# A change to a kernel

A Trainium2 kernel in Tile for eight cores. Each change is traced through the code before it is run; then its result is given, and at the end why.

## The inputs

From the reference program:

~~~python
D_MODEL = 1024
BATCH = 1
SEQ = 512
DEPTH = 1
DILATED_GROUPS = ((128, 1), (512, 4), (2048, 16))
N_ATT_GROUPS = 3
ATT_HEADS_PER_GROUP = 4
ATT_HEAD_DIM = 128
ATT_WIDTH = N_ATT_GROUPS * ATT_HEADS_PER_GROUP * ATT_HEAD_DIM
ATT_OUT_WIDTH = ATT_HEADS_PER_GROUP * ATT_HEAD_DIM
ATT_Q_BLOCK = 128
ROPE_THETA = 500000.0
ROPE_DIMS = ATT_HEAD_DIM // 4
MLSTM_HEADS = 4
MLSTM_WIDTH = D_MODEL
MLSTM_HEAD_DIM = MLSTM_WIDTH // MLSTM_HEADS
MLSTM_CHUNK = 64
CONV_WIDTH = 4
D_FF = ((8 * D_MODEL // 3 + 127) // 128) * 128
RMS_EPS = 1e-6
COL_SIZES = (ATT_WIDTH, ATT_WIDTH, ATT_WIDTH, 2 * MLSTM_WIDTH, MLSTM_WIDTH, MLSTM_WIDTH,
             MLSTM_HEADS, MLSTM_HEADS, D_MODEL, D_MODEL)
IN_WIDTH = 3 * ATT_WIDTH + 4 * MLSTM_WIDTH + 2 * MLSTM_HEADS + 2 * D_MODEL
kernel_name = 'hybrid_dilated_attn_mlstm_macaron_block'
_drawn_inputs = setup_float32
def setup_float32(seed: int = 0) -> dict:
    key = jax.random.key(0)
    ks = jax.random.split(key, 24)
    f32 = jnp.float32
    def dense(k, fan_in, shape):
        return jax.random.normal(k, (DEPTH,) + shape, f32) * (fan_in ** -0.5)
    def gain(k, n):
        return 1.0 + 0.05 * jax.random.normal(k, (DEPTH, n), f32)
    return {
        'x': jax.random.normal(ks[0], (BATCH, SEQ, D_MODEL), f32),
        'ffn1_pre_g': gain(ks[1], D_MODEL),
        'ffn1_w_gate': dense(ks[2], D_MODEL, (D_MODEL, D_FF)),
        'ffn1_w_up': dense(ks[3], D_MODEL, (D_MODEL, D_FF)),
        'ffn1_w_down': dense(ks[4], D_FF, (D_FF, D_MODEL)),
        'ffn1_post_g': gain(ks[5], D_MODEL),
        'mix_pre_g': gain(ks[6], D_MODEL),
        'w_in': dense(ks[7], D_MODEL, (D_MODEL, IN_WIDTH)),
        'conv_w': dense(ks[8], CONV_WIDTH, (CONV_WIDTH, 2 * MLSTM_WIDTH)),
        'conv_b': 0.01 * jax.random.normal(ks[9], (DEPTH, 2 * MLSTM_WIDTH), f32),
        'mlstm_i_bias': 0.1 * jax.random.normal(ks[10], (DEPTH, MLSTM_HEADS), f32),
        'mlstm_f_bias': jnp.linspace(3.0, 6.0, MLSTM_HEADS, dtype=f32)[None, :]
                        + 0.1 * jax.random.normal(ks[11], (DEPTH, MLSTM_HEADS), f32),
        'mlstm_head_g': gain(ks[12], MLSTM_WIDTH),
        'w_att_branch': dense(ks[13], ATT_OUT_WIDTH, (ATT_OUT_WIDTH, D_MODEL)),
        'w_mlstm_branch': dense(ks[14], MLSTM_WIDTH, (MLSTM_WIDTH, D_MODEL)),
        'w_out': dense(ks[15], D_MODEL, (D_MODEL, D_MODEL)),
        'mix_post_g': gain(ks[16], D_MODEL),
        'ffn2_pre_g': gain(ks[17], D_MODEL),
        'ffn2_w_gate': dense(ks[18], D_MODEL, (D_MODEL, D_FF)),
        'ffn2_w_up': dense(ks[19], D_MODEL, (D_MODEL, D_FF)),
        'ffn2_w_down': dense(ks[20], D_FF, (D_FF, D_MODEL)),
        'ffn2_post_g': gain(ks[21], D_MODEL),
    }
def setup_float32(seed=0):
    import zlib
    import numpy as np
    out = dict(_drawn_inputs(seed))
    spreads = {}
    factors = {'conv_b': 8.0, 'mlstm_i_bias': 200.0, 'ffn2_post_g': 3.476}
    for name, (base, spread) in spreads.items():
        noise = np.random.default_rng([zlib.crc32(name.encode()), seed]).standard_normal(out[name].shape)
        drawn = base * np.exp(spread * noise) if base else spread * noise
        out[name] = __import__('jax').numpy.asarray(drawn.astype(out[name].dtype))
    for name, factor in factors.items():
        out[name] = (out[name] * factor).astype(out[name].dtype)
    return out
def setup_inputs():
    return {k: jnp.asarray(v).astype(jnp.bfloat16) for k, v in setup_float32(0).items()}
~~~

## The kernel

This version passes the check below.

~~~python
import math
import numpy as np
import ml_dtypes
import concourse.bass as bass
from concourse import mybir
BF = mybir.dt.bfloat16
F32 = mybir.dt.float32
I32 = mybir.dt.int32
AF = mybir.ActivationFunctionType
OP = mybir.AluOpType
AX = mybir.AxisListType
RG = [list(range(8))]
EPS = 1e-6
W8 = ("core_a", "core_b", "hbm")
HT = 256
NEG = -1e9
C2 = 0.140625
def input_shard_spec():
    spec = {}
    for f in ("ffn1", "ffn2"):
        spec[f + "_w_gate"] = (None, None, W8)
        spec[f + "_w_up"] = (None, None, W8)
        spec[f + "_w_down"] = (None, W8, None)
    spec["w_att_branch"] = (None, None, W8)
    spec["w_mlstm_branch"] = (None, None, W8)
    spec["w_out"] = (None, W8, None)
    return spec
def _consts():
    p = np.arange(128)[:, None]
    ident = np.eye(128, dtype=np.float32)
    masks = []
    for width, window, dil in ((256, 128, 1), (512, 512, 4), (512, 2048, 16)):
        s_rel = np.arange(width)[None, :] - (width - 128)
        dist = p - s_rel
        ok = (dist >= 0) & (dist % dil == 0) & (dist <= window)
        masks.append(np.where(ok, 0.0, NEG))
    half = 16
    inv = 500000.0 ** (-(np.arange(half, dtype=np.float64) * 2.0 / 32))
    ang = np.arange(512)[None, :] * inv[:, None]
    cos = np.concatenate([np.cos(ang), np.cos(ang)], 0)
    sin = np.concatenate([np.sin(ang), np.sin(ang)], 0)
    rot = np.zeros((32, 32))
    for i in range(16):
        rot[16 + i, i] = -1.0
        rot[i, 16 + i] = 1.0
    cb = np.concatenate([ident] + masks, 1).astype(ml_dtypes.bfloat16)
    cr = np.concatenate([cos, sin, rot], 1).astype(ml_dtypes.bfloat16)
    big = np.where(p > np.arange(128)[None, :], 1e30, 0.0)
    cf = np.concatenate([ident, big], 1).astype(np.float32)
    return cb, cf, cr
class Weaver:
    def __init__(self):
        self.clock = 0.0
        self.done = set()
    def run(self, *streams):
        live = []
        for prio, (name, gen, deps) in enumerate(streams):
            live.append([prio, name, gen, deps, self.clock])
        while live:
            best = None
            for st in live:
                if not all(d in self.done for d in st[3]):
                    continue
                key = (max(st[4], self.clock), st[0])
                if best is None or key < best[0]:
                    best = (key, st)
            assert best is not None, [st[1] for st in live]
            st = best[1]
            self.clock = max(self.clock, st[4])
            try:
                y = next(st[2])
            except StopIteration:
                self.done.add(st[1])
                for o in live:
                    if st[1] in o[3]:
                        o[4] = max(o[4], self.clock)
                live.remove(st)
                continue
            if isinstance(y, tuple):
                st[4] = self.clock + y[1]
            else:
                self.clock += y
                st[4] = self.clock
def kernel(tc, ins, outs):
    nc = tc.nc
    out = outs[0][0]
    x = ins["x"][0]
    pid = nc.partition_id()
    par = pid % 2
    hd = pid // 2
    cb_np, cf_np, cr_np = _consts()
    cb_d = nc.inline_tensor(cb_np, name="cbconst")
    cr_d = nc.inline_tensor(cr_np, name="crconst")
    cf_d = nc.inline_tensor(cf_np, name="cfconst")
    with tc.sbuf_pool(name="wt", bufs=1) as wp, tc.sbuf_pool(name="wk", bufs=2) as kp, \
            tc.psum_pool(name="ps", bufs=8) as pp:
        def bank(shape, dt=F32):
            return pp.tile(shape, dt, name="bk", tag="bk")
        early = tc.sbuf_pool(name="early", bufs=2)
        ep = early.__enter__()
        xr = ep.tile([128, 4, 1024], BF, name="xr", bufs=1)
        cb = wp.tile([128, cb_np.shape[1]], BF, name="cb")
        cr = wp.tile([32, cr_np.shape[1]], BF, name="cr")
        cf = wp.tile([128, 256], F32, name="cf")
        gr = wp.tile([48, 128], BF, name="gr")
        g1 = wp.tile([8, 128], BF, name="g1")
        gr2 = wp.tile([18, 128], BF, name="gr2")
        cbr = wp.tile([1, 4, 128], BF, name="cbr")
        own = wp.tile([64, 1024], BF, name="own")
        ifb = wp.tile([128, 2], BF, name="ifb")
        wT = wp.tile([128, 8, 6, 128], BF, name="wT")
        wV = wp.tile([128, 8, 3, 128], BF, name="wV")
        wG = wp.tile([128, 8, 2, 128], BF, name="wG")
        wa = wp.tile([128, 4, 128], BF, name="wa")
        wm = wp.tile([128, 8, 128], BF, name="wm")
        wo = wp.tile([128, 1024], BF, name="wo")
        def vec(nm):
            return ins[nm][0].rearrange("(a c) -> a c", c=128)
        def ffn_tiles(f):
            wg = wp.tile([128, 8, 352], BF, name=f + "g", tag="wg")
            wu = wp.tile([128, 8, 352], BF, name=f + "u", tag="wu")
            wd = wp.tile([128, 3, 1024], BF, name=f + "d", tag="wd")
            return wg, wu, wd
        def load_w(f, nm, t):
            for k in (0, 4):
                nc.sync.dma_start(out=t[:, k:k + 4], in_=ins[f + nm][0].rearrange("(k p) c -> p k c", p=128)[:, k:k + 4])
        def load_dn(f, t):
            ds = ins[f + "_w_down"][0]
            nc.sync.dma_start(out=t[2][:, 0:2], in_=ds[0:256, :].rearrange("(k p) c -> p k c", p=128))
            nc.sync.dma_start(out=t[2][:96, 2], in_=ds[256:352, :])
        def gate(dst, src):
            nc.vector.tensor_copy(dst, src)
        w1 = ffn_tiles("ffn1")
        win = ins["w_in"][0].rearrange("(k p) c -> p k c", p=128)
        e1 = hd * 128 + hd * par * 128
        a_off = [0, 1536, 512, 2048, 1024, 2560]
        m_off = [4608, 4736, 5632, 5760, 7680, 7808]
        def load_x(a):
            nc.sync.dma_start(out=xr[:, a], in_=x[a * 128:(a + 1) * 128, :])
        nc.sync.dma_start(out=xr[:, 0], in_=x[0:128, :])
        nc.scalar.dma_start(out=xr[:, 1], in_=x[128:256, :])
        nc.scalar.dma_start(out=cb[:, 0:128], in_=cb_d[:, 0:128])
        nc.scalar.dma_start(out=g1[:], in_=vec("ffn1_pre_g"))
        load_w("ffn1", "_w_gate", w1[0])
        load_w("ffn1", "_w_up", w1[1])
        load_dn("ffn1", w1)
        nc.sync.dma_start(out=xr[:, 2:4], in_=x[256:512, :].rearrange("(a p) d -> p a d", p=128))
        for h in range(2):
            nc.gpsimd.dma_start(out=own[32 * h:32 * h + 32, :], in_=x[bass.ds(pid * 32 + 256 * h, 32), :])
        for i, nm in enumerate(("ffn1_pre_g", "ffn1_post_g", "mix_pre_g", "mix_post_g", "ffn2_pre_g", "ffn2_post_g")):
            nc.sync.dma_start(out=gr[8 * i:8 * i + 8, :], in_=vec(nm))
        for j in range(6):
            nc.sync.dma_start(out=wT[:, :, j], in_=win[:, :, bass.ds(e1 + par * (m_off[j] - a_off[j]) + a_off[j], 128)])
        nc.gpsimd.dma_start(out=gr2[0:2, :], in_=ins["mlstm_head_g"][0, bass.ds(hd * 256, 256)].rearrange("(a c) -> a c", c=128))
        for i in range(2):
            nc.gpsimd.dma_start(out=gr2[2 + 8 * i:10 + 8 * i, :], in_=ins["conv_w"][0, :, bass.ds(hd * 256 + 1024 * i, 256)].rearrange("j (a c) -> j a c", c=128))
        def load_V(src):
            nc.gpsimd.tensor_copy(wV[0:1, 0, 0, 0:1], src)
            for j in range(2):
                nc.sync.dma_start(out=wV[:, :, j], in_=win[:, :, bass.ds(e1 + par * (6656 + 128 * j - 3072 - 512 * j) + 3072 + 512 * j, 128)])
            for i, nm in enumerate(("mlstm_i_bias", "mlstm_f_bias")):
                nc.sync.dma_start(out=ifb[:, i:i + 1], in_=ins[nm][0:1, bass.ds(hd, 1)].to_broadcast([128, 1]))
            nc.sync.dma_start(out=cf[:], in_=cf_d[:, :])
            nc.sync.dma_start(out=wV[:, :, 2], in_=win[:, :, bass.ds(hd * 128 - hd * par * 127 + par * (8704 - 4096) + 4096, 128)])
        def load_mid(src):
            gate(cb[0:1, 128:129], src)
            nc.sync.dma_start(out=cb[:, 128:], in_=cb_d[:, 128:])
            nc.sync.dma_start(out=cr[:], in_=cr_d[:, :])
            for i in range(2):
                nc.sync.dma_start(out=cbr[0:1, 2 * i:2 * i + 2, :].rearrange("p a c -> p (a c)"), in_=ins["conv_b"][0:1, bass.ds(hd * 256 + 1024 * i, 256)])
        def load_G(src):
            nc.gpsimd.tensor_copy(wG[0:1, 0, 0, 0:1], src)
            for j in range(2):
                nc.sync.dma_start(out=wG[:, :, j], in_=win[:, :, bass.ds(pid * 128 + 8712 + 1024 * j, 128)])
            nc.sync.dma_start(out=wa[:], in_=ins["w_att_branch"][0].rearrange("(k p) c -> p k c", p=128))
        def load_F(src):
            w2 = ffn_tiles("ffn2")
            gate(wm[0:1, 0, 0:1], src)
            nc.sync.dma_start(out=wm[:], in_=ins["w_mlstm_branch"][0].rearrange("(k p) c -> p k c", p=128))
            nc.sync.dma_start(out=wo[:], in_=ins["w_out"][0])
            gate(w2[0][0:1, 0, 0:1], src)
            load_w("ffn2", "_w_gate", w2[0])
            load_w("ffn2", "_w_up", w2[1])
            load_dn("ffn2", w2)
            box["w2"] = w2
        ident = cb[:, 0:128]
        mask = [cb[:, 128:384], cb[:, 384:896], cb[:, 896:1408]]
        cosT = cr[:, 0:512]
        sinT = cr[:, 512:1024]
        rotM = cr[:, 1024:1056]
        identf = cf[:, 0:128]
        bigm = cf[:, 128:256]
        epsc = wp.tile([128, 1], F32, name="epsc")
        nc.vector.memset(epsc[:], EPS)
        ones = wp.tile([128, 128], BF, name="ones")
        nc.vector.memset(ones[:], 1.0)
        one1 = wp.tile([128, 1], F32, name="one1")
        nc.vector.memset(one1[:], 1.0)
        onesf = wp.tile([128, HT], F32, name="onesf")
        nc.vector.memset(onesf[:], 1.0)
        onesb = wp.tile([1, HT], BF, name="onesb")
        nc.vector.memset(onesb[:], 1.0)
        gT1 = wp.tile([128, 8], F32, name="gT1")
        def rsqrt(v, n, dt=F32, p=128):
            y = kp.tile([p, n], F32, name=f"rsy{n}")
            t = kp.tile([p, n], F32, name=f"rst{n}")
            o = kp.tile([p, n], dt, name=f"rso{n}")
            nc.vector.tensor_scalar(y[:].bitcast(I32), v[:].bitcast(I32), -0.5, 1597463007.0, op0=OP.mult, op1=OP.add)
            nc.vector.tensor_tensor(t[:], y[:], y[:], op=OP.mult)
            nc.vector.scalar_tensor_tensor(t[:], t[:], 0.375, v[:], op0=OP.mult, op1=OP.mult)
            nc.vector.scalar_tensor_tensor(t[:], t[:], -1.25, t[:], op0=OP.add, op1=OP.mult)
            nc.vector.scalar_tensor_tensor(o[:], t[:], 0.703125, y[:], op0=OP.add, op1=OP.mult)
            return o
        hx = ep.tile([128, 8, 512], BF, name="hx", bufs=1)
        W = Weaver()
        def pre_x(a):
            junk = ep.tile([128, 1024], BF, name="junk")
            ss = kp.tile([128, 1], F32, name="ss")
            if a % 2 == 0:
                nc.scalar.activation(junk[:], xr[:, a], AF.Square, accum_out=ss[:])
            else:
                nc.vector.scalar_tensor_tensor(junk[:], xr[:, a], 1.0, xr[:, a], op0=OP.mult, op1=OP.mult, accum_out=ss[:])
            yield ("w", 1.2)
            rt = kp.tile([128, 1], F32, name="rt")
            nc.scalar.activation(rt[:], ss[:], AF.Sqrt, bias=epsc[:], scale=1.0 / 1024)
            rr = kp.tile([128, 1], F32, name="rr")
            nc.vector.reciprocal(rr[:], rt[:])
            dx = kp.tile([128, 128], BF, name="dx")
            nc.vector.tensor_scalar(dx[:], ident, rr[:], None, op0=OP.mult)
            yield ("w", 0.8)
            yield from spread(a, dx)
        def setup_g1():
            yield ("w", 1.5)
            pg = bank([128, 8], BF)
            nc.tensor.transpose(pg[:], g1[:], cb[0:8, 0:8])
            nc.vector.tensor_copy(gT1[:], pg[:])
        def pre_x2():
            yield ("w", 3.0)
            v = kp.tile([128, 2], F32, name="ssv")
            for a in (2, 3):
                junk = ep.tile([128, 1024], BF, name="junk")
                nc.vector.scalar_tensor_tensor(junk[:], xr[:, a], 1.0, xr[:, a], op0=OP.mult, op1=OP.mult, accum_out=v[:, a - 2:a - 1])
                yield ("w", 1.2)
            nc.vector.tensor_scalar(v[:], v[:], C2 / 1024, C2 * EPS, op0=OP.mult, op1=OP.add)
            r = rsqrt(v, 2)
            yield ("w", 1.2)
            for a in (2, 3):
                dx = kp.tile([128, 128], BF, name="dx")
                nc.vector.tensor_scalar(dx[:], ident, r[:, a - 2:a - 1], None, op0=OP.mult)
                yield ("w", 0.4)
                yield from spread(a, dx)
        def spread(a, dx):
            for q in range(2):
                pt = bank([128, 4, 128])
                for j in range(4):
                    d = 4 * q + j
                    nc.tensor.matmul(pt[:, j], lhsT=xr[:, a, 128 * d:128 * d + 128], rhs=dx[:], start=True, stop=True)
                hq = hx[:, 4 * q:4 * q + 4, 128 * a:128 * a + 128]
                if q == 0:
                    nc.vector.tensor_tensor(hq, pt[:], gT1[:, 0:4].unsqueeze(2).to_broadcast([128, 4, 128]), op=OP.mult)
                else:
                    for j in range(4):
                        nc.scalar.activation(hq[:, j], pt[:, j], AF.Copy, scale=gT1[:, 4 + j:5 + j])
                yield 0.43
            yield ("w", 1.0)
        gT = wp.tile([128, 48], F32, name="gT")
        xs = [wp.tile([128, 8, 32], F32, name=f"xs{h}") for h in range(2)]
        def gcol(i):
            return gT[:, 8 * i:8 * i + 8]
        def setup_own():
            yield ("w", 9.0)
            pg = bank([128, 48], BF)
            nc.tensor.transpose(pg[:], gr[:], cb[0:48, 0:48])
            nc.vector.tensor_copy(gT[:], pg[:])
            po = bank([128, 8, 64], BF)
            for d in range(8):
                nc.tensor.transpose(po[:, d], own[:, 128 * d:128 * d + 128], cb[0:64, 0:64])
            for h in range(2):
                nc.vector.tensor_copy(xs[h][:], po[:, :, 32 * h:32 * h + 32])
            yield 0.5
        def exchange(dst, src, kind, pat, stream):
            with tc.collective(replica_groups=RG, shared_outs=[dst], sems=1, stream=stream) as cc:
                (recv,) = cc.sems
                inc = cc.remote_dma_broadcast_einops(dst, src, remote_sem=recv, **{kind: pat})
                cc.wait_inc(recv, inc, acquire=[dst])
        def a2a(nm, src, h, q):
            rcv = kp.tile([128, 8, 128], BF, name=f"{nm}{q}", tag=f"rcv{q}")
            exchange(rcv[:], src[:].rearrange("p s d f -> p s (d f)"), "rearrange", "R P S F -> S P R F", f"s{h}{q}")
            return rcv
        def srcs(nm):
            return [kp.tile([128, 8, 4, 32], BF, name=f"{nm}{q}", tag=f"src{q}") for q in range(2)]
        def evict_part(i, src, ps, sc=None):
            o = src[i // 2][:, :, 2 * (i % 2):2 * (i % 2) + 2, :].rearrange("p s d f -> p d s f")
            v = ps[:].rearrange("p d (s f) -> p d s f", f=32)
            if i % 2 == 0:
                nc.scalar.activation(o, v, AF.Copy, scale=sc or 1.0)
            elif sc:
                nc.vector.tensor_scalar(o, v, sc, None, op0=OP.mult)
            else:
                nc.vector.tensor_copy(o, v)
        MS = ((0, 128), (128, 128), (256, 96))
        def ffn(nm, h, rhs, w, box, hook=None, lat=3.5):
            wg, wu, wd = w()
            act = kp.tile([128, 3, HT], BF, name=nm + "act", tag="act")
            for m, (o, sz) in enumerate(MS):
                ps = bank([128, 2, HT])
                for j, ww in ((0, wg), (1, wu)):
                    for k in range(8):
                        nc.tensor.matmul(ps[:sz, j], lhsT=ww[:, k, o:o + sz], rhs=rhs(k), start=k == 0, stop=k == 7)
                        if k == 3 or (k == 7 and j == 0):
                            yield 0.52
                sg = kp.tile([128, HT], BF, name="sg")
                nc.scalar.activation(sg[:sz], ps[:sz, 0], AF.Silu)
                nc.vector.tensor_tensor(act[:sz, m], ps[:sz, 1], sg[:sz], op=OP.mult)
                yield 0.52
            yield ("w", 0.7)
            src = srcs(nm + "src")
            box[nm] = []
            for i in range(4):
                ps = bank([128, 2, HT])
                for j in range(2):
                    d = 2 * i + j
                    for m, (o, sz) in enumerate(MS):
                        nc.tensor.matmul(ps[:, j], lhsT=wd[:sz, m, 128 * d:128 * d + 128], rhs=act[:sz, m], start=m == 0, stop=m == 2)
                evict_part(i, src, ps)
                if i % 2 == 1:
                    box[nm].append(a2a(nm + "rcv", src[i // 2], h, i // 2))
                yield 0.8
            if hook:
                hook(box[nm][0][0:1, 0, 0:1])
            yield ("w", lat)
        def bc(ap2):
            return ap2.unsqueeze(1).to_broadcast([128, 8, 32])
        def sumsq(sq):
            ps = bank([128, 32])
            for d in range(8):
                nc.tensor.matmul(ps[:], lhsT=ones[:], rhs=sq[:, d], start=d == 0, stop=d == 7)
            v = kp.tile([128, 32], F32, name="nv")
            nc.vector.tensor_scalar(v[:], ps[:], C2 / 1024, C2 * EPS, op0=OP.mult, op1=OP.add)
            return rsqrt(v, 32)
        def total(ps, rcv):
            for q in range(2):
                for r in range(8):
                    nc.tensor.matmul(ps[:, 4 * q:4 * q + 4], lhsT=ident, rhs=rcv[q][:, r].rearrange("p (d f) -> p d f", f=32), start=r == 0, stop=r == 7)
        def post_norm(h, rcv, gi, half):
            ps = bank([128, 8, 32])
            total(ps, rcv)
            sq = kp.tile([128, 8, 32], BF, name="nsq")
            nc.scalar.activation(sq[:], ps[:], AF.Square)
            u = kp.tile([128, 8, 32], F32, name="nu")
            nc.vector.scalar_tensor_tensor(u[:], ps[:], half, gcol(gi).unsqueeze(2).to_broadcast([128, 8, 32]), op0=OP.mult, op1=OP.mult)
            yield 1.05
            yield ("w", 0.6)
            rr = sumsq(sq)
            nc.vector.tensor_tensor(u[:], u[:], bc(rr[:]), op=OP.mult)
            nc.vector.tensor_tensor(xs[h][:], xs[h][:], u[:], op=OP.add)
            yield 0.2
        def pre_norm(nm, h, gi, box, hook=None):
            sq = kp.tile([128, 8, 32], BF, name="psq")
            nc.scalar.activation(sq[:], xs[h][:], AF.Square)
            u = kp.tile([128, 8, 32], F32, name="pu")
            nc.vector.tensor_tensor(u[:], xs[h][:], gcol(gi).unsqueeze(2).to_broadcast([128, 8, 32]), op=OP.mult)
            W.done.add(nm + "psq")
            yield ("w", 2.2)
            rr = sumsq(sq)
            hl = kp.tile([128, 8, 32], BF, name=nm + "hl", tag="hl")
            nc.vector.tensor_tensor(hl[:], u[:], bc(rr[:]), op=OP.mult)
            ev = kp.tile([128, 8, 8, 32], BF, name=nm + "ev", tag="ev")
            exchange(ev[:], hl[:], "repeat", "R p d f -> S p d R f", f"s{h}")
            box[nm] = ev
            if hook:
                hook(hl[0:1, 0, 0:1])
            yield 0.2
            yield ("w", 3.8)
        box = {}
        def norm1(h, hook):
            yield from post_norm(h, box[f"f1{h}"], 1, 0.5)
            yield from pre_norm(f"m{h}", h, 2, box, hook)
        gT2 = wp.tile([128, 18], F32, name="gT2")
        hg = wp.tile([128, 2], F32, name="hg")
        dg = wp.tile([128, 16, 128], BF, name="dg")
        def setup_conv():
            yield ("w", 8.0)
            pg = bank([128, 18], BF)
            nc.tensor.transpose(pg[:], gr2[:], cb[0:18, 0:18])
            nc.vector.tensor_copy(gT2[:], pg[:])
            nc.vector.tensor_scalar(hg[:], gT2[:, 0:2], 8.0, None, op0=OP.mult)
            yield 0.1
            for i in range(4):
                for j in range(4):
                    c = 2 + 8 * (i // 2) + 2 * j + (i % 2)
                    nc.gpsimd.tensor_scalar(dg[:, 4 * i + j], ident, gT2[:, c:c + 1], None, op0=OP.mult)
                yield ("w", 1.0)
        raw = wp.tile([128, 6, 4 + 512], BF, name="raw")
        nc.vector.memset(raw[:, :, 0:4], 0.0)
        vt = wp.tile([128, 4, 384], BF, name="vt")
        iff = wp.tile([128, 4, 8], F32, name="iff")
        sgt = [wp.tile([128, 2, HT], BF, name=f"sgt{h}") for h in range(2)]
        def proj_v(h):
            ev = box[f"m{h}"]
            for b in range(2):
                ps = bank([128, 384])
                for k in range(8):
                    nc.tensor.matmul(ps[:], lhsT=ev[:, k, 4 * b:4 * b + 4, :].rearrange("p r f -> p (r f)"), rhs=wV[:, k], start=k == 0, stop=k == 7)
                    if k == 3:
                        yield 0.8
                nc.vector.tensor_copy(iff[:, 2 * h + b], ps[:, 256:264])
                nc.vector.tensor_copy(vt[:, 2 * h + b], ps[:])
                yield 0.8
        def proj_t(h):
            ev = box[f"m{h}"]
            for i in range(3):
                ps = bank([128, 2, HT])
                for j in range(2):
                    for k in range(8):
                        nc.tensor.matmul(ps[:, j], lhsT=wT[:, k, 2 * i + j], rhs=ev[:, k], start=k == 0, stop=k == 7)
                        if k == 3 or (k == 7 and j == 0):
                            yield 0.52
                o = raw[:, 2 * i:2 * i + 2, 4 + HT * h:4 + HT * h + HT]
                if i % 2 == 0:
                    nc.scalar.activation(o, ps[:], AF.Copy)
                else:
                    nc.vector.tensor_copy(o, ps[:])
                W.done.add(f"T{h}_{i}")
                yield 0.52
            yield ("w", 0.7)
        def proj_g(h):
            ev = box[f"m{h}"]
            ps = bank([128, 2, HT])
            for j in range(2):
                for k in range(8):
                    nc.tensor.matmul(ps[:, j], lhsT=wG[:, k, j], rhs=ev[:, k], start=k == 0, stop=k == 7)
                    if k == 3 or (k == 7 and j == 0):
                        yield 0.52
            nc.scalar.activation(sgt[h][:], ps[:], AF.Tanh, scale=0.5)
            yield 0.52
        mo = [wp.tile([128, 2, HT], BF, name=f"mo{h}") for h in range(2)]
        SC = 128.0 ** -0.5
        for h in range(2):
            nc.gpsimd.memset(mo[h][:, 1], 0.0)
        def rope(h, j, lat=0.0):
            sl = slice(4 + HT * h, 4 + HT * h + HT)
            cs = cosT[:, HT * h:HT * h + HT].unsqueeze(1).to_broadcast([32, 2, HT])
            sn = sinT[:, HT * h:HT * h + HT].unsqueeze(1).to_broadcast([32, 2, HT])
            rw = raw[0:32, 2 * j:2 * j + 2, sl]
            yield ("w", lat)
            t1 = kp.tile([32, 2, HT], BF, name="rt1")
            nc.vector.tensor_tensor(t1[:], rw, cs, op=OP.mult)
            ps = bank([128, 2, HT])
            nc.tensor.matmul(ps[:32], lhsT=rotM, rhs=rw, start=True, stop=True)
            t2 = kp.tile([32, 2, HT], BF, name="rt2")
            nc.vector.tensor_tensor(t2[:], ps[:32], sn, op=OP.mult)
            nc.vector.tensor_tensor(rw, t1[:], t2[:], op=OP.add)
            yield 0.27
            yield ("w", 1.2)
        def attn_block(h, b):
            yield from attn_a(h, b)
            yield from attn_b(h, b)
        soft = {}
        def attn_a(h, b):
            m3 = kp.tile([128, 3], F32, name="m3")
            l3 = wp.tile([128, 3], F32, name=f"l3_{b}", tag=f"l3{b % 2}")
            nb = kp.tile([128, 1], F32, name="nb")
            sps, info = [], []
            for g in range(3):
                b0 = max(0, b - 1) if g == 0 else 0
                n = (b + 1 - b0) * 128
                ps = bank([128, 512])
                nc.tensor.matmul(ps[:, :n], lhsT=raw[:, 2 * g, 4 + 128 * b:4 + 128 * b + 128], rhs=raw[:, 2 * g + 1, 4 + 128 * b0:4 + 128 * b0 + n], start=True, stop=False)
                w = 256 if g == 0 else 512
                nc.tensor.matmul(ps[:, :n], lhsT=ident, rhs=mask[g][:, w - n:w], start=False, stop=True)
                nc.vector.tensor_reduce(m3[:, g:g + 1], ps[:, :n], axis=AX.X, op=OP.max)
                sps.append(ps)
                info.append((b0, n))
                yield n / 512 * 0.52
            nc.vector.tensor_reduce(nb[:], m3[:], axis=AX.X, op=OP.max, negate=True)
            nc.vector.tensor_scalar(nb[:], nb[:], SC, None, op0=OP.mult)
            pr = wp.tile([128, 10, 128], BF, name=f"pr_{b}", tag=f"pr{b % 2}")
            chunks = []
            for g in range(3):
                b0, n = info[g]
                c0 = len(chunks)
                nc.scalar.activation(pr[:, c0:c0 + n // 128].rearrange("p c f -> p (c f)"), sps[g][:, :n], AF.Exp, bias=nb[:], scale=SC, accum_out=l3[:, g:g + 1])
                chunks += [(g, b0 + i) for i in range(n // 128)]
            soft[b] = pr, l3, chunks
            yield ("w", 0.8 + len(chunks) * 0.15 + 0.6)
        def attn_b(h, b):
            pr, l3, chunks = soft[b]
            rl = kp.tile([128, 1], F32, name="rl")
            nc.vector.tensor_reduce(rl[:], l3[:], axis=AX.X, op=OP.add)
            nc.vector.reciprocal(rl[:], rl[:])
            dl = kp.tile([128, 128], BF, name="dl")
            nc.vector.tensor_scalar(dl[:], ident, rl[:], None, op0=OP.mult)
            yield ("w", 0.6)
            pT = kp.tile([128, 10, 128], BF, name="pT")
            for c0 in range(0, len(chunks), 4):
                n = min(4, len(chunks) - c0)
                ps = bank([128, 4, 128])
                for i in range(n):
                    nc.tensor.matmul(ps[:, i], lhsT=pr[:, c0 + i], rhs=dl[:], start=True, stop=True)
                if (c0 // 4) % 2 == 0:
                    nc.scalar.activation(pT[:, c0:c0 + n], ps[:, :n], AF.Copy)
                else:
                    nc.vector.tensor_copy(pT[:, c0:c0 + n], ps[:, :n])
                yield n * 0.07
            yield ("w", 0.7)
            op = bank([128, 128])
            for i, (g, kb) in enumerate(chunks):
                nc.tensor.matmul(op[:], lhsT=vt[:, kb, 128 * g:128 * g + 128], rhs=pT[:, i], start=i == 0, stop=i == len(chunks) - 1)
            nc.vector.tensor_copy(mo[h][:, 0, 128 * (b - 2 * h):128 * (b - 2 * h) + 128], op[:])
            yield len(chunks) * 0.07
        qk = wp.tile([128, 4, 512], BF, name="qk")
        Fb = wp.tile([128, 512], F32, name="Fb")
        Mb = wp.tile([128, 512], F32, name="Mb")
        acol = wp.tile([128, 4], F32, name="acol")
        ml = {}
        def mconv(h):
            t0 = HT * h
            sl = slice(t0, t0 + HT)
            for i in range(2):
                ps = bank([128, 2, HT])
                for jj in range(2):
                    t = 2 * i + jj
                    nc.tensor.matmul(ps[:, jj], lhsT=cbr[0:1, t], rhs=onesb[:], start=True, stop=False)
                    for j in range(4):
                        nc.tensor.matmul(ps[:, jj], lhsT=dg[:, 4 * t + j], rhs=raw[:, t, 1 + t0 + j:1 + t0 + j + HT], start=False, stop=j == 3)
                th = kp.tile([128, 2, HT], F32, name="th", bufs=1)
                nc.scalar.activation(th[:], ps[:], AF.Tanh, scale=0.5)
                nc.vector.scalar_tensor_tensor(qk[:, 2 * i:2 * i + 2, sl], th[:], 1.0, ps[:], op0=OP.add, op1=OP.mult)
                yield 1.3
            yield ("w", 1.4)
        def mgate_a(h):
            gi = wp.tile([128, 2], F32, name=f"gi{h}")
            nc.vector.tensor_scalar(gi[:], iff[:, 2 * h:2 * h + 2, 0], ifb[:, 0:1], None, op0=OP.add)
            gf = wp.tile([128, 2], F32, name=f"gf{h}")
            nc.vector.tensor_scalar(gf[:], iff[:, 2 * h:2 * h + 2, 4], ifb[:, 1:2], None, op0=OP.add)
            ab = wp.tile([128, 2], F32, name=f"ab{h}")
            nc.scalar.activation(ab[:], gf[:], AF.Abs)
            nc.scalar.activation(ab[:], ab[:], AF.Exp, scale=-1.0)
            nc.scalar.activation(ab[:], ab[:], AF.Ln, bias=one1[:])
            ml[h] = gi, gf, ab
            yield ("w", 4.0)
        def mgate(h):
            t0 = HT * h
            sl = slice(t0, t0 + HT)
            gi, gf, ab = ml[h]
            lf = kp.tile([128, 2], F32, name="lf")
            nc.vector.scalar_tensor_tensor(lf[:], gf[:], 0.0, ab[:], op0=OP.min, op1=OP.subtract)
            ps = bank([128, 2, HT])
            for kd, col in ((0, lf), (1, gi)):
                for j in range(2):
                    nc.tensor.matmul(ps[:, kd, 128 * j:128 * j + 128], lhsT=col[:, j:j + 1].to_broadcast([128, 128]), rhs=identf, start=True, stop=True)
            nc.vector.tensor_tensor_scan(Fb[:, sl], onesf[:], ps[:, 0], 0.0 if h == 0 else Fb[:, t0 - 1:t0], op0=OP.mult, op1=OP.add)
            A = kp.tile([128, HT], F32, name="A")
            nc.vector.tensor_tensor(A[:], ps[:, 1], Fb[:, sl], op=OP.subtract)
            nc.vector.tensor_tensor_scan(Mb[:, sl], A[:], A[:], 0.0 if h == 0 else Mb[:, t0 - 1:t0], op0=OP.max, op1=OP.max)
            nm = kp.tile([128, HT], F32, name="nm")
            nc.vector.scalar_tensor_tensor(nm[:], Fb[:, sl], -1.0, Mb[:, sl], op0=OP.mult, op1=OP.subtract)
            nc.vector.tensor_scalar(nm[:], nm[:], 40.0, None, op0=OP.min)
            Md = wp.tile([128, 2, 128], F32, name=f"Md{h}")
            nc.vector.tensor_tensor(Md[:], Mb[:, sl].rearrange("p (a b) -> p a b", a=2), bigm.unsqueeze(1).to_broadcast([128, 2, 128]), op=OP.add)
            yield 1.0
            yield ("w", 2.4)
            pc = bank([128, 4])
            for j in range(2):
                nc.tensor.matmul(pc[:, j:j + 1], lhsT=A[0:1, 128 * j:128 * j + 128], rhs=one1[0:1], start=True, stop=True)
            for j in range(2):
                nc.tensor.matmul(pc[:, 2 + j:3 + j], lhsT=nm[0:1, 128 * j:128 * j + 128], rhs=one1[0:1], start=True, stop=True)
            nc.vector.tensor_copy(acol[:, 2 * h:2 * h + 2], pc[:, 0:2])
            G = wp.tile([128, 2], F32, name=f"G{h}")
            nc.scalar.activation(G[:], pc[:, 2:4], AF.Exp, scale=2.0)
            ml[h] = G, Md
            yield 0.5
        def mogate(h):
            t0 = HT * h
            og = wp.tile([128, 2, HT], F32, name=f"og{h}")
            nc.scalar.activation(og[:], raw[:, 4:6, 4 + t0:4 + t0 + HT], AF.Tanh, scale=0.5)
            for v in range(2):
                nc.vector.tensor_scalar(og[:, v], og[:, v], 1.0, hg[:, v:v + 1], op0=OP.add, op1=OP.mult)
            ml["og", h] = og
            yield ("w", 0.1)
        def mmain(h):
            t0 = HT * h
            sl = slice(t0, t0 + HT)
            og, (G, Md) = ml["og", h], ml[h]
            wTl = wp.tile([128, 4, HT], BF, name="wTl", tag="wTl")
            ml[h] = og, G, wTl
            for s in range(2 * h + 2):
                E = kp.tile([128, HT], F32, name="E")
                lo = 128 if s == 2 * h + 1 else 0
                if s < 2 * h:
                    nc.scalar.activation(E[:], Mb[:, sl], AF.Exp, bias=acol[:, s:s + 1], scale=-1.0)
                else:
                    j = s - 2 * h
                    nc.scalar.activation(E[:, 128 * j:128 * j + 128], Md[:, j], AF.Exp, bias=acol[:, s:s + 1], scale=-1.0)
                    if j == 0:
                        nc.scalar.activation(E[:, 128:], Mb[:, t0 + 128:t0 + 256], AF.Exp, bias=acol[:, s:s + 1], scale=-1.0)
                sp = bank([128, HT])
                for d in range(2):
                    nc.tensor.matmul(sp[:, lo:], lhsT=qk[:, 2 + d, 128 * s:128 * s + 128], rhs=qk[:, d, t0 + lo:t0 + HT], start=d == 0, stop=d == 1)
                nc.vector.scalar_tensor_tensor(wTl[:, s, lo:], sp[:, lo:], 1.0 / 64, E[:, lo:], op0=OP.mult, op1=OP.mult)
                yield 0.27
            yield ("w", 0.8)
        def mnum(h):
            og, G, wTl = ml[h]
            pn = bank([128, 2, HT])
            ns = 2 * h + 2
            for v in range(2):
                for s in range(ns):
                    lo = 128 if s == ns - 1 else 0
                    nc.tensor.matmul(pn[:, v, lo:], lhsT=vt[:, s, 128 * v:128 * v + 128], rhs=wTl[:, s, lo:], start=s == 0, stop=s == ns - 1)
            nums = kp.tile([128, 2, HT], F32, name="nums", bufs=1)
            nsq = kp.tile([128, 2, HT], BF, name="nsq2")
            nc.scalar.activation(nsq[:], pn[:], AF.Square, scale=0.375)
            nc.vector.tensor_tensor(nums[:], pn[:], og[:], op=OP.mult)
            yield ns * 0.26
            yield ("w", 0.5)
            pd = bank([128, 4])
            for j in range(2):
                for s in range(2 * h + j + 1):
                    nc.tensor.matmul(pd[:, j:j + 1], lhsT=wTl[:, s, 128 * j:128 * j + 128], rhs=ones[:, 0:1], start=s == 0, stop=s == 2 * h + j)
            for j in range(2):
                for v in range(2):
                    nc.tensor.matmul(pd[:, 2 + j:3 + j], lhsT=nsq[:, v, 128 * j:128 * j + 128], rhs=ones[:, 0:1], start=v == 0, stop=v == 1)
            dm = kp.tile([128, 2], F32, name="dm")
            nc.vector.tensor_copy(dm[:], pd[:, 0:2])
            nc.vector.tensor_tensor(dm[:], dm[:], dm[:], op=OP.mult)
            nc.vector.tensor_tensor(dm[:], dm[:], G[:], op=OP.max)
            s2 = kp.tile([128, 2], F32, name="s2")
            nc.vector.scalar_tensor_tensor(s2[:], dm[:], C2 * 256 * EPS, pd[:, 2:4], op0=OP.mult, op1=OP.add)
            s2 = rsqrt(s2, 2, BF)
            yield 0.4
            yield ("w", 1.8)
            pr = bank([128, 2, 128])
            for j in range(2):
                nc.tensor.matmul(pr[:, j], lhsT=s2[:, j:j + 1].to_broadcast([128, 128]), rhs=ident, start=True, stop=True)
            nc.vector.tensor_tensor(mo[h][:], nums[:], pr[:].rearrange("p a b -> p (a b)").unsqueeze(1).to_broadcast([128, 2, HT]), op=OP.mult)
            yield 0.54
        def gather_mix(h):
            mx = wp.tile([128, 8, 2, HT], BF, name=f"mx{h}")
            exchange(mx[:].rearrange("p r a f -> p r (a f)"), mo[h][:].rearrange("p a f -> p (a f)"), "repeat", "R p f -> S p R f", f"s{h}")
            return mx
        def branch(h, src, lat=4.5):
            mx = box[f"mx{h}"]
            yield ("w", lat)
            ps = bank([128, 2, HT])
            for i in range(4):
                nc.tensor.matmul(ps[:, 0], lhsT=wa[:, i], rhs=mx[:, 2 * i, 0], start=i == 0, stop=i == 3)
            for i in range(8):
                nc.tensor.matmul(ps[:, 1], lhsT=wm[:, i], rhs=mx[:, 2 * (i // 2) + 1, i % 2], start=i == 0, stop=i == 7)
            yield 1.6
            t = kp.tile([128, 2, HT], BF, name="brt")
            nc.vector.scalar_tensor_tensor(t[:], sgt[h][:], 1.0, ps[:], op0=OP.add, op1=OP.mult)
            mg = kp.tile([128, HT], BF, name="mg")
            nc.vector.tensor_tensor(mg[:], t[:, 0], t[:, 1], op=OP.add)
            yield ("w", 0.8)
            for i in range(4):
                ps = bank([128, 2, HT])
                for j in range(2):
                    d = 2 * i + j
                    nc.tensor.matmul(ps[:, j], lhsT=wo[:, 128 * d:128 * d + 128], rhs=mg[:], start=True, stop=True)
                evict_part(i, src, ps, 0.5)
                if h == 1 and i % 2 == 1:
                    box["y1"].append(a2a("yrcv1", src[i // 2], 1, i // 2))
                yield 0.27
        def ysrc(h):
            return srcs(f"ysrc{h}")
        def finish_mix(h, lat):
            yield ("w", lat)
            yield from post_norm(h, box[f"y{h}"], 3, 1.0)
            yield from pre_norm(f"n{h}", h, 4, box)
        def tail(h):
            xT = lp.tile([32, 1024], F32, name="xT")
            for q in range(2):
                pt = bank([32, 4, 128])
                for j in range(4):
                    nc.tensor.matmul(pt[:, j], lhsT=xs[h][:, 4 * q + j], rhs=identf, start=True, stop=True)
                nc.scalar.activation(xT[:, 512 * q:512 * q + 512], pt[:].rearrange("p d f -> p (d f)"), AF.Copy)
                yield 1.05
            yield ("w", 1.8)
            ps = bank([128, 8, 32])
            total(ps, box[f"f2{h}"])
            sq = kp.tile([128, 8, 32], BF, name="nsq")
            nc.scalar.activation(sq[:], ps[:], AF.Square)
            u = kp.tile([128, 8, 32], BF, name="xb")
            nc.vector.scalar_tensor_tensor(u[:], ps[:], 0.5, gcol(5).unsqueeze(2).to_broadcast([128, 8, 32]), op0=OP.mult, op1=OP.mult)
            yield 1.05
            yield ("w", 0.5)
            pv = bank([32, 1])
            for d in range(8):
                nc.tensor.matmul(pv[:], lhsT=sq[:, d], rhs=ones[:, 0:1], start=d == 0, stop=d == 7)
            v = kp.tile([32, 1], F32, name="tv")
            nc.vector.tensor_scalar(v[:], pv[:], C2 / 1024, C2 * EPS, op0=OP.mult, op1=OP.add)
            rr = rsqrt(v, 1, p=32)
            pt = bank([32, 8, 128], BF)
            for d in range(8):
                nc.tensor.transpose(pt[:, d], u[:, d], ident)
            pf = pt[:].rearrange("p d f -> p (d f)")
            ot = kp.tile([32, 1024], BF, name="ot")
            yield 0.8
            for q in range(2):
                c = slice(512 * q, 512 * q + 512)
                nc.vector.scalar_tensor_tensor(ot[:, c], pf[:, c], rr[:], xT[:, c], op0=OP.mult, op1=OP.add)
                oe = lp.tile([32, 8, 512], BF, name=f"oe{h}{q}", tag=f"oe{q}")
                exchange(oe[:], ot[:, c], "repeat", "R p f -> S p R f", f"s{h}{q}")
                nc.sync.dma_start(out=out[HT * h:HT * h + HT, c].rearrange("(r f) d -> f r d", f=32), in_=oe[:])
            yield ("w", 0.5)
        def delayed(us, gen):
            yield ("w", us)
            yield from gen
        def fork(even, odd, streams):
            c0 = W.clock
            d0 = set(W.done)
            with tc.If(par == 0) as cmp:
                W.run(*even(), *streams())
            c1 = W.clock
            W.clock, W.done = c0, d0
            with cmp.Else():
                W.run(*odd(), *streams())
            W.clock = max(W.clock, c1)
        sched = tc.manual_schedule(engines={mybir.EngineType.PE, mybir.EngineType.Activation, mybir.EngineType.DVE, mybir.EngineType.Pool, mybir.EngineType.SP})
        sched.__enter__()
        dm0 = kp.tile([128, 1], F32, name="dm0")
        nc.scalar.activation(dm0[:], epsc[:], AF.Sqrt)
        W.run(
            ("pre0", pre_x(0), ()),
            ("pre1", pre_x(1), ()),
            ("g1", setup_g1(), ()),
            ("pre2", pre_x2(), ("pre0", "pre1")),
            ("own", setup_own(), ()),
            ("conv", setup_conv(), ("pre0", "pre1")),
            ("n10", norm1(0, load_mid), ("f10", "own")),
            ("n11", norm1(1, load_F), ("f11",)),
            ("f10", ffn("f10", 0, lambda k: hx[:, k, 0:HT], lambda: w1, box, load_V), ("pre0", "pre1")),
            ("f11", ffn("f11", 1, lambda k: hx[:, k, HT:2 * HT], lambda: w1, box, load_G), ("pre2",)),
            ("mga0", mgate_a(0), ("V0", "m1psq")),
            ("V0", proj_v(0), ("n10",)),
            ("T0", proj_t(0), ("V0",)),
            ("G0", proj_g(0), ("T0",)),
        )
        early.__exit__(None, None, None)
        late = tc.sbuf_pool(name="late", bufs=1, reuse_waits="tile")
        lp = late.__enter__()
        fork(
            lambda: (*((f"rope0{j}", rope(0, j), ()) for j in range(3)),
                     ("at0", attn_block(0, 0), ("rope00", "rope01", "rope02")), ("at1", attn_block(0, 1), ("rope00", "rope01", "rope02")),
                     *((f"rope1{j}", rope(1, j, 0.8), (f"T1_{j}",)) for j in range(3))),
            lambda: (("mgate0", mgate(0), ()), ("mconv0", mconv(0), ()), ("mog0", mogate(0), ("mconv0",)),
                     ("mmain0", mmain(0), ("mog0", "mgate0")), ("mnum0", mnum(0), ("mmain0",)),
                     ("mga1", mgate_a(1), ("V1", "mmain0")), ("mgate1", mgate(1), ("mga1", "mnum0"))),
            lambda: (("V1", proj_v(1), ()), ("T1", proj_t(1), ())),
        )
        box["mx0"] = gather_mix(0)
        ys0 = ysrc(0)
        fork(
            lambda: (("b0", branch(0, ys0), ()), ("at2a", attn_a(1, 2), ()), ("at2b", attn_b(1, 2), ("at2a",)),
                     ("at3a", attn_a(1, 3), ())),
            lambda: (("b0", branch(0, ys0), ()), ("mconv1", mconv(1), ()),
                     ("mog1", mogate(1), ("mconv1",)), ("mmain1", mmain(1), ("mog1",))),
            lambda: (),
        )
        box["y0"] = [a2a("yrcv0", ys0[q], 0, q) for q in range(2)]
        fork(
            lambda: (("at3", attn_b(1, 3), ()),),
            lambda: (("mnum1", mnum(1), ()),),
            lambda: (("G1", proj_g(1), ()),),
        )
        box["mx1"] = gather_mix(1)
        ys1 = ysrc(1)
        box["y1"] = []
        W.run(
            ("fm0", finish_mix(0, 1.0), ()),
            ("b1", branch(1, ys1, 6.0), ()),
            ("fm1", finish_mix(1, 3.5), ("b1",)),
            ("f20", ffn("f20", 0, lambda k: box["n0"][:, k], lambda: box["w2"], box, lat=0.1), ("fm0",)),
            ("t0", tail(0), ("f20",)),
            ("f21", ffn("f21", 1, lambda k: box["n1"][:, k], lambda: box["w2"], box, lat=0.1), ("fm1",)),
            ("t1", tail(1), ("f21",)),
        )
        sched.__exit__(None, None, None)
        late.__exit__(None, None, None)
~~~

## The check

Each version is built for the chip and then run in the instruction-level simulator with its race detector on. The run must end, and the outputs must be finite and agree with the reference within bounds. A version can fail by a data race, a semaphore race, a deadlock, NaN or inf, wrong values, a read of memory that it has not written, or a refusal by the build. The simulator fills memory that was never written with NaN and refuses most reads of bytes that still belong to an earlier tile. Tile gives a tile its slot at its first write; tiles of one tag take their slots in the order in which the code first writes them, while other ready work may be reordered; a deadlock over slots is found when the kernel is built.

## Change 1, to the kernel above

~~~diff
--- before.py
+++ after.py
@@ -138,8 +138,8 @@
         def load_x(a):
             nc.sync.dma_start(out=xr[:, a], in_=x[a * 128:(a + 1) * 128, :])
         nc.sync.dma_start(out=xr[:, 0], in_=x[0:128, :])
+        nc.scalar.dma_start(out=cb[:, 0:128], in_=cb_d[:, 0:128])
         nc.scalar.dma_start(out=xr[:, 1], in_=x[128:256, :])
-        nc.scalar.dma_start(out=cb[:, 0:128], in_=cb_d[:, 0:128])
         nc.scalar.dma_start(out=g1[:], in_=vec("ffn1_pre_g"))
         load_w("ffn1", "_w_gate", w1[0])
         load_w("ffn1", "_w_up", w1[1])
@@ -230,31 +230,36 @@
             yield ("w", 0.8)
             yield from spread(a, dx)
         def setup_g1():
-            yield ("w", 1.5)
             pg = bank([128, 8], BF)
             nc.tensor.transpose(pg[:], g1[:], cb[0:8, 0:8])
             nc.vector.tensor_copy(gT1[:], pg[:])
         def pre_x2():
             yield ("w", 3.0)
             v = kp.tile([128, 2], F32, name="ssv")
-            for a in (2, 3):
-                junk = ep.tile([128, 1024], BF, name="junk")
-                nc.vector.scalar_tensor_tensor(junk[:], xr[:, a], 1.0, xr[:, a], op0=OP.mult, op1=OP.mult, accum_out=v[:, a - 2:a - 1])
-                yield ("w", 1.2)
+            junk = ep.tile([128, 1024], BF, name="junk")
+            nc.vector.scalar_tensor_tensor(junk[:], xr[:, 2], 1.0, xr[:, 2], op0=OP.mult, op1=OP.mult, accum_out=v[:, 0:1])
+            junk = ep.tile([128, 1024], BF, name="junk")
+            nc.scalar.activation(junk[:], xr[:, 3], AF.Square, accum_out=v[:, 1:2])
+            yield ("w", 1.3)
             nc.vector.tensor_scalar(v[:], v[:], C2 / 1024, C2 * EPS, op0=OP.mult, op1=OP.add)
             r = rsqrt(v, 2)
             yield ("w", 1.2)
+            dxs = []
             for a in (2, 3):
                 dx = kp.tile([128, 128], BF, name="dx")
                 nc.vector.tensor_scalar(dx[:], ident, r[:, a - 2:a - 1], None, op0=OP.mult)
-                yield ("w", 0.4)
-                yield from spread(a, dx)
+                dxs.append(dx)
+            yield ("w", 0.4)
+            for a in (2, 3):
+                yield from spread(a, dxs[a - 2])
         def spread(a, dx):
             for q in range(2):
                 pt = bank([128, 4, 128])
                 for j in range(4):
                     d = 4 * q + j
                     nc.tensor.matmul(pt[:, j], lhsT=xr[:, a, 128 * d:128 * d + 128], rhs=dx[:], start=True, stop=True)
+                if a + q == 0:
+                    setup_g1()
                 hq = hx[:, 4 * q:4 * q + 4, 128 * a:128 * a + 128]
                 if q == 0:
                     nc.vector.tensor_tensor(hq, pt[:], gT1[:, 0:4].unsqueeze(2).to_broadcast([128, 4, 128]), op=OP.mult)
@@ -268,7 +273,7 @@
         def gcol(i):
             return gT[:, 8 * i:8 * i + 8]
         def setup_own():
-            yield ("w", 9.0)
+            yield ("w", 13.5)
             pg = bank([128, 48], BF)
             nc.tensor.transpose(pg[:], gr[:], cb[0:48, 0:48])
             nc.vector.tensor_copy(gT[:], pg[:])
@@ -380,7 +385,7 @@
         hg = wp.tile([128, 2], F32, name="hg")
         dg = wp.tile([128, 16, 128], BF, name="dg")
         def setup_conv():
-            yield ("w", 8.0)
+            yield ("w", 6.0)
             pg = bank([128, 18], BF)
             nc.tensor.transpose(pg[:], gr2[:], cb[0:18, 0:18])
             nc.vector.tensor_copy(gT2[:], pg[:])
@@ -634,20 +639,23 @@
             pr = bank([128, 2, 128])
             for j in range(2):
                 nc.tensor.matmul(pr[:, j], lhsT=s2[:, j:j + 1].to_broadcast([128, 128]), rhs=ident, start=True, stop=True)
-            nc.vector.tensor_tensor(mo[h][:], nums[:], pr[:].rearrange("p a b -> p (a b)").unsqueeze(1).to_broadcast([128, 2, HT]), op=OP.mult)
+            for v in range(2):
+                nc.vector.tensor_tensor(mo[h][:, v], nums[:, v], pr[:].rearrange("p a b -> p (a b)"), op=OP.mult)
             yield 0.54
         def gather_mix(h):
-            mx = wp.tile([128, 8, 2, HT], BF, name=f"mx{h}")
-            exchange(mx[:].rearrange("p r a f -> p r (a f)"), mo[h][:].rearrange("p a f -> p (a f)"), "repeat", "R p f -> S p R f", f"s{h}")
+            mx = [wp.tile([128, 8, HT], BF, name=f"mx{h}{a}") for a in range(2)]
+            for a in range(2):
+                exchange(mx[a][:], mo[h][:, a], "repeat", "R p f -> S p R f", f"s{h}{a}")
             return mx
         def branch(h, src, lat=4.5):
             mx = box[f"mx{h}"]
             yield ("w", lat)
             ps = bank([128, 2, HT])
             for i in range(4):
-                nc.tensor.matmul(ps[:, 0], lhsT=wa[:, i], rhs=mx[:, 2 * i, 0], start=i == 0, stop=i == 3)
-            for i in range(8):
-                nc.tensor.matmul(ps[:, 1], lhsT=wm[:, i], rhs=mx[:, 2 * (i // 2) + 1, i % 2], start=i == 0, stop=i == 7)
+                nc.tensor.matmul(ps[:, 0], lhsT=wa[:, i], rhs=mx[0][:, 2 * i], start=i == 0, stop=i == 3)
+            for a in range(2):
+                for i in range(4):
+                    nc.tensor.matmul(ps[:, 1], lhsT=wm[:, 2 * i + a], rhs=mx[a][:, 2 * i + 1], start=a + i == 0, stop=a + i == 4)
             yield 1.6
             t = kp.tile([128, 2, HT], BF, name="brt")
             nc.vector.scalar_tensor_tensor(t[:], sgt[h][:], 1.0, ps[:], op0=OP.add, op1=OP.mult)
@@ -725,7 +733,6 @@
         W.run(
             ("pre0", pre_x(0), ()),
             ("pre1", pre_x(1), ()),
-            ("g1", setup_g1(), ()),
             ("pre2", pre_x2(), ("pre0", "pre1")),
             ("own", setup_own(), ()),
             ("conv", setup_conv(), ("pre0", "pre1")),
@@ -744,34 +751,30 @@
         fork(
             lambda: (*((f"rope0{j}", rope(0, j), ()) for j in range(3)),
                      ("at0", attn_block(0, 0), ("rope00", "rope01", "rope02")), ("at1", attn_block(0, 1), ("rope00", "rope01", "rope02")),
-                     *((f"rope1{j}", rope(1, j, 0.8), (f"T1_{j}",)) for j in range(3))),
+                     *((f"rope1{j}", rope(1, j, 0.8), (f"T1_{j}",)) for j in range(3)),
+                     ("at2a", attn_a(1, 2), ("rope10", "rope11", "rope12"))),
             lambda: (("mgate0", mgate(0), ()), ("mconv0", mconv(0), ()), ("mog0", mogate(0), ("mconv0",)),
                      ("mmain0", mmain(0), ("mog0", "mgate0")), ("mnum0", mnum(0), ("mmain0",)),
-                     ("mga1", mgate_a(1), ("V1", "mmain0")), ("mgate1", mgate(1), ("mga1", "mnum0"))),
+                     ("mga1", mgate_a(1), ("V1", "mmain0")), ("mgate1", mgate(1), ("mga1", "mnum0")),
+                     ("mconv1", delayed(0.7, mconv(1)), ("T1_1",)), ("mog1", delayed(0.7, mogate(1)), ("T1_2",))),
             lambda: (("V1", proj_v(1), ()), ("T1", proj_t(1), ())),
         )
         box["mx0"] = gather_mix(0)
         ys0 = ysrc(0)
         fork(
-            lambda: (("b0", branch(0, ys0), ()), ("at2a", attn_a(1, 2), ()), ("at2b", attn_b(1, 2), ("at2a",)),
-                     ("at3a", attn_a(1, 3), ())),
-            lambda: (("b0", branch(0, ys0), ()), ("mconv1", mconv(1), ()),
-                     ("mog1", mogate(1), ("mconv1",)), ("mmain1", mmain(1), ("mog1",))),
-            lambda: (),
+            lambda: (("b0", branch(0, ys0, 0.0), ()), ("at2b", attn_b(1, 2), ()),
+                     ("at3a", attn_a(1, 3), ()), ("at3b", attn_b(1, 3), ("at3a",))),
+            lambda: (("b0", branch(0, ys0, 0.0), ()), ("mmain1", mmain(1), ()), ("mnum1", mnum(1), ("mmain1",))),
+            lambda: (("G1", proj_g(1), ()),),
         )
         box["y0"] = [a2a("yrcv0", ys0[q], 0, q) for q in range(2)]
-        fork(
-            lambda: (("at3", attn_b(1, 3), ()),),
-            lambda: (("mnum1", mnum(1), ()),),
-            lambda: (("G1", proj_g(1), ()),),
-        )
         box["mx1"] = gather_mix(1)
         ys1 = ysrc(1)
         box["y1"] = []
         W.run(
             ("fm0", finish_mix(0, 1.0), ()),
             ("b1", branch(1, ys1, 6.0), ()),
-            ("fm1", finish_mix(1, 3.5), ("b1",)),
+            ("fm1", finish_mix(1, 2.4), ("b1",)),
             ("f20", ffn("f20", 0, lambda k: box["n0"][:, k], lambda: box["w2"], box, lat=0.1), ("fm0",)),
             ("t0", tail(0), ("f20",)),
             ("f21", ffn("f21", 1, lambda k: box["n1"][:, k], lambda: box["w2"], box, lat=0.1), ("fm1",)),
~~~

### Trace

1. The diff in order.
   - Load order: the `cb` load now precedes the `xr[:, 1]` load on the scalar queue.
   - `setup_g1` loses its only `yield`; it touches `g1`, `cb`, one bank and `gT1`. `spread` now calls it at `a + q == 0`.
   - `pre_x2`: one square moves to `nc.scalar`. Two `dx` tiles are made before both spreads (tags `junk`, `dx`, tile `v`).
   - Delays change in `setup_own`, `setup_conv`, and later in `fm1`.
   - `mnum`: the final multiply is split over `v`.
   - `gather_mix`: two tiles `mx{h}{a}` and two exchanges, on streams `s{h}{a}`. `branch` gets new indices.
   - Stream lists: `g1` goes. `at2a`, `mconv1` and `mog1` move to the first fork. `at3b`, `mnum1` and `G1` move to the second. The third fork goes. `y0` is sent after the larger fork.

2. Is `setup_g1()` still a generator whose body never runs? Its body is now `bank`, `transpose` and `tensor_copy`, with no `yield`, so a call executes it. Removing the stream entry matches this.

3. Can `gT1` be read before it is written? In the Weaver, pre0 runs at clock 0 and sleeps to 1.2, then pre1 does the same. At 1.2 both run in priority order and sleep to 2.0. At (2.0, 0) pre0 enters `spread(0, dx)`: four matmuls into `pt`, then `setup_g1()`, then the read `gT1[:, 0:4]`. After `yield 0.43` both are ready at 2.43 and pre0 wins again. So the first reader of `gT1` follows its writer in program order, and pre1's reads come later. `pt` and `pg` are separate banks. The `cb` and `g1` loads are issued before either use.

4. `pre_x2` by hand. DVE writes `v[:, 0:1]`, ACT writes `v[:, 1:2]`, and DVE then reads all of `v`, a tracked dependency on both. `junk` has two slots: the third tile takes pre0's and the fourth pre1's, whose users are already emitted because pre2 depends on both.

5. Do two live `dx` tiles deadlock on `bufs=2`? Tiles 1 and 2 belong to pre0 and pre1, whose `spread` matmuls are emitted. Tiles 3 and 4 take those slots, and no fifth exists. `dxs[a - 2]` gives index 0 for a=2 and 1 for a=3, matching `r[:, a - 2:a - 1]`. This closes.

6. The changed delays alter only emission order. `n10` depends on `("f10", "own")`, so `gT` and `xs` are written before `post_norm` reads them, even with 13.5. `gr2` is loaded before the streams start, so `setup_conv` at 6.0 waits only for a DMA already issued.

7. The `mnum` split: `mo[h][:, v]` and `nums[:, v]` are [128, 256], and `pr` flattened is 2·128 = 256. One input is in PSUM and one in SBUF, which the Trainium skill's "PSUM — Partial Sum Buffer" allows for VectorE. Both halves are written before the exchange reads them.

8. `gather_mix` bytes: previously 8·2·256·2 = 8192 per h; now two tiles of 4096. There is no growth, and the four names are distinct. The source is [128, 256] and the destination [128, 8, 256], which fits "R p f -> S p R f".

9. Who writes the zero half on even cores? `nc.gpsimd.memset(mo[h][:, 1], 0.0)` at setup; even cores write `mo[h][:, 0]` in `attn_b`. Odd cores overwrite both halves. Each exchange therefore has written bytes.

10. Can sharing `s00` with `a2a` let one exchange's increments meet another's wait? The sequence on s00 becomes f10 q0, mx00, y0 q0, f20 q0, tail q0, in the same order on every core, because `gather_mix` lies outside the forks. On an even core the a=1 source is ready early, but the send is still emitted after the first fork, and that fork's inputs came from the `m0` gather, hence from f10 on all cores. That causality covers q1 of f10 too, since `total` reads both `rcv[q]`. On the next step, `y0` reads products of both mx tiles. Streams s00 and s01 already alternate `a2a` with tail's repeat exchange. The inside of `tc.collective` is not printed; nothing printed shows unordered rounds.

11. `branch` indices: a=0 takes wm 0, 2, 4, 6 with `mx[0][:, 1, 3, 5, 7]`; a=1 takes wm 1, 3, 5, 7 with `mx[1]` at the same ranks. The old pairing `mx[:, 2 * (i // 2) + 1, i % 2]` gives the same pairs. `start` is true only at (0,0). `stop` at sum 4 is only (1,3), as a=0 reaches 3. The `ps[:, 0]` group is finished before the second `start` clears bits in the shared bank, so its data stays.

12. First fork, even. `at2a` waits for rope10 to rope12, which need T1_0 to T1_2. V1 takes 3.2 and T1 about 6.2 of clock. Does `pr_2`, tag `pr0` with one slot, meet a live `pr_0`? `at0` has higher priority and needs only a few units, so `attn_b(0, 0)` is emitted long before rope12 ends near 11. The same holds for `l30`. The keys and queries of block 2 and the keys of blocks 0 and 1 are roped by then.

13. First fork, odd. `mconv1` waits for T1_1, which follows T1_0, and reads `raw[:, 0:4]` only; `mog1` waits for T1_2 and reads `raw[:, 4:6]`. `qk` columns 256:512 are disjoint from mmain0's. `th` has one slot but is used up between yields. `ml["og", 1]` is set before the second fork. `fork` restores `W.done` for the Else, and `streams()` builds fresh generators.

14. Second fork. `soft[2]` comes from `at2a`; `at3b` waits for `at3a`, whose `pr1` slot was last read by at1. On odd cores `mmain1` finds `ml[1] = G, Md` from mgate1, and `mnum1` depends on `mmain1`. Tag `wTl` was released by mnum0. `nums` likewise.

15. Banks in the second fork: held over yields are one for `b0`, three for `at3a` and one for G1; `attn_b` uses its banks between yields. Six at most against eight. With lat 0.0 PE meets the mx0 wait first. Can that close a cycle? Every core emits its `mo[0]` work and both sends before this fork, so no sender waits behind it.

16. `y0` and `mx1` still precede their readers. `fm1` depends on `b1`, so both entries of `box["y1"]` exist.

17. Weighing: no fault was met in any step. The riskiest new access is the mx exchange on s00 to s11, where the even core's zero half is ready early. It is closed by the calls' place after the first fork, which consumed f10 and m0 from all cores, for s00 and s01, and f11 and m1, for s10 and s11. The slot move of `pr_2` comes second and closes on emission order. The forecast is a pass.

Verdict before the run: it passes the check (chance of passing: 83 in 100).

### Result

The version passed the check.

## Why change 1 passed

A near version read memory that it had not written, or went out of bounds:

~~~text
concourse.bass_interp.WorkerFailure: Worker process crashed during simulation: 1 (exit code 1), 2 (exit code 1), 3 (exit code 1), 4 (exit code 1), 5 (exit code 1), 6 (exit code 1), 7 (exit code 1), 8 (exit code 1)
Worker 1 raised RuntimeError: Attempt to read data for sbuf tensor gT1_170 (id: 30) accessed memory that's uninitialized
(The other workers' errors are in this exception's `raised`, and on stderr.)
~~~

From that version to this one:

~~~diff
--- before.py
+++ after.py
@@ -231,5 +231,4 @@
             yield from spread(a, dx)
         def setup_g1():
-            yield ("w", 2.2)
             pg = bank([128, 8], BF)
             nc.tensor.transpose(pg[:], g1[:], cb[0:8, 0:8])
@@ -260,4 +259,6 @@
                     d = 4 * q + j
                     nc.tensor.matmul(pt[:, j], lhsT=xr[:, a, 128 * d:128 * d + 128], rhs=dx[:], start=True, stop=True)
+                if a + q == 0:
+                    setup_g1()
                 hq = hx[:, 4 * q:4 * q + 4, 128 * a:128 * a + 128]
                 if q == 0:
@@ -733,5 +734,4 @@
             ("pre0", pre_x(0), ()),
             ("pre1", pre_x(1), ()),
-            ("g1", setup_g1(), ()),
             ("pre2", pre_x2(), ("pre0", "pre1")),
             ("own", setup_own(), ()),
~~~

The most fragile place is the new path to `gT1`. With `yield ("w", 1.5)` gone, `setup_g1` is a plain function. `spread` calls it under `if a + q == 0:`, just before the first read, `gT1[:, 0:4].unsqueeze(2)`. `pre0` is picked first at clock 2.0, so the transpose and `nc.vector.tensor_copy(gT1[:], pg[:])` are traced before any reader. `pre0` and `pre1` share the delays of `pre_x`, so a change of these keeps `pre0` first.

The near version kept the stream with `yield ("w", 2.2)`. There `pre0` sleeps 1.2, then 0.8, and reads `gT1` at clock 2.0, ahead of the writer at 2.2. The Weaver's clock fixes only the order in which code is traced. Tile derives a read-after-write wait only from a write traced earlier, so this reader had nothing to wait for. The message agrees: `gT1_170` "accessed memory that's uninitialized". All three hunks bear on it: the delay removed, the call placed, the stream dropped.

In the kernel before the change the same unlisted dependency existed, and 1.5 below 2.0 alone protected it. The deciding rule comes from the code and Tile's tracing order, confirmed by the message.

The two `mx` exchanges of each `h` also hold. Those of `h` 0 follow the join of the first fork on every core, those of `h` 1 the join of the second, and `acquire=[dst]` makes the later reads wait for each count.

On a chip. No chip run of this version is shown, and a pass in the simulator leaves that open.

The trace in hindsight. The forecast was right. Step 3 decided it: it ran the Weaver to 2.0 and found the writer of `gT1` ahead of its first reader, which is the point the near version breaks.

Step 12 is false in "rope12 ends near 11". On the even arm V1 and T1 add 3.2 and 6.24, rope00 to rope02 with at0 and at1 add 3.24, and rope10 and rope11 add 0.54. The 0.8, 0.27 and 1.2 of rope12 come on top, so it ends near 15.5. The slot conclusion stands.

Step 6 argues from `n10` alone. `n11` also reads `gT` and `xs[1]` and lists only `f11`. No listed dependency covers it: the yields of `f11` add up to 13.64 and start after `pre2`, which sleeps 3.0 first, so the clock puts `own` at 13.5 ahead of it.

Step 10 rested in part on the inside of `tc.collective`, which is not printed. The pass settles in the simulator its doubt about rounds on the shared streams.

To carry over. When the delay of a traced stream changes, or a stream becomes a plain call, compare the clock at which it writes a tile with the clock of the first reader, unless a listed dependency or program order already puts the write first.
